# A change to a kernel

A Trainium2 kernel in raw Bass. Each change is traced through the code before it is run; then its result is given, and at the end why.

## The inputs

From the reference program:

~~~python
D_MODEL = 1024
BATCH = 1
SEQ = 512
DEPTH = 2
GRID_W = 64
CTX_LEN = 256
EPS = 1e-6
RET_HEADS = 8
RET_DV = D_MODEL // RET_HEADS
RET_DK = RET_DV // 2
RET_CHUNK = 128
ROPE_BASE = 10000.0
CONF_WIDTH = D_MODEL // 2
CONF_TAPS = 31
HY_WIDTH = D_MODEL // 2
HY_ORDER = 2
HY_SHORT_TAPS = 3
HY_BANDS = 16
HY_EMB = 2 * HY_BANDS + 1
HY_HIDDEN = 64
HY_DECAY_SHORT_PCT = 0.3
HY_DECAY_LONG_PCT = 1.5
HY_DECAY_TARGET = 1e-2
PEER_HEADS = 8
PEER_NKEYS = 128
PEER_EXPERTS = PEER_NKEYS * PEER_NKEYS
PEER_DKEY = D_MODEL // PEER_HEADS
PEER_TOPK = 16
PEER_TOKEN_BLOCK = 128
N_BRANCH = 3
OFF_Q = 0
OFF_K = OFF_Q + RET_HEADS * RET_DK
OFF_V = OFF_K + RET_HEADS * RET_DK
OFF_G = OFF_V + RET_HEADS * RET_DV
OFF_CONF = OFF_G + RET_HEADS * RET_DV
OFF_HY = OFF_CONF + 2 * CONF_WIDTH
OFF_GATE = OFF_HY + (HY_ORDER + 1) * HY_WIDTH
IN_COLS = OFF_GATE + N_BRANCH * D_MODEL
kernel_name = "hybrid_retention_conformer_hyena_peer_dit"
~~~

The reference program's inputs, by name, type and shape:

~~~text
x: float32 [1, 512, 1024]
c: float32 [1, 1024]
ctx: float32 [1, 256, 1024]
c_ctx: float32 [1024]
ada_w: float32 [2, 1024, 6144]
ada_b: float32 [2, 6144]
norm1_g: float32 [2, 1024]
norm2_g: float32 [2, 1024]
w_in: float32 [2, 1024, 8704]
ret_decay_logit: float32 [2, 2, 8]
ret_gn_g: float32 [2, 1024]
w_br_ret: float32 [2, 1024, 1024]
conf_dw_w: float32 [2, 31, 512]
conf_dw_b: float32 [2, 512]
conf_ln_g: float32 [2, 512]
conf_ln_b: float32 [2, 512]
w_br_conf: float32 [2, 512, 1024]
hy_short_w: float32 [2, 3, 1536]
hy_short_b: float32 [2, 1536]
hy_w1: float32 [2, 33, 64]
hy_b1: float32 [2, 64]
hy_freq: float32 [2, 64]
hy_w2: float32 [2, 64, 64]
hy_b2: float32 [2, 64]
hy_w3: float32 [2, 64, 2048]
hy_b3: float32 [2, 2048]
hy_bias: float32 [2, 2, 512]
w_br_hy: float32 [2, 512, 1024]
w_out: float32 [2, 1024, 1024]
peer_wq: float32 [2, 1024, 1024]
peer_keys: float32 [2, 8, 2, 128, 64]
peer_u: float32 [2, 16384, 1024]
peer_v: float32 [2, 16384, 1024]
final_g: float32 [1024]
~~~

## The kernel

This version passes the check below. Parts that the changes do not touch are left out, as marked.

~~~python
import math
from contextlib import ExitStack
import numpy as np
import concourse.bass as bass
from concourse import mybir
F32 = mybir.dt.float32
U32 = mybir.dt.uint32
F32R = mybir.dt.float32r
BF16 = mybir.dt.bfloat16
ALU = mybir.AluOpType
ACT = mybir.ActivationFunctionType
AX = mybir.AxisListType
ds = bass.ds
P = 128
D = 1024
KC = D // P
SEQ, CTX = 512, 256
# ... lines 18 to 21 left out
TAPS, HALF = 31, 15
# ... lines 23 to 38 left out
        self.sem = stack.enter_context(nc.semaphore(name))
        self.base = 0
    def at(self, n):
        return n + self.base
    def add(self, n):
        self.base += n
def build(nc, xT, cT, ctxT, final_g, ada, mix, peer_u, peer_uv, peer_rows, peer_v, par, hw1, hw2, hw3, keys, k_mats, k_rope,
          k_dec, k_decc, k_feat_x, k_feat_c, k_win_x, k_win_c, k_dft_x, k_dft_c, out):
    stack = ExitStack()
    with stack:
        M0 = -(-(14208 + NPAR + 267) // 8) * 8
# ... lines 50 to 52 left out
        ps = stack.enter_context(nc.psum_tensor("psum", [P, 8, 512], F32))
        spec_d = nc.dram_tensor("spec_scratch", (2, 2, P, 4 * 2 * 512), F32, kind="Internal").ap()
        gate_d = nc.dram_tensor("gate_scratch", (NK, P, SEQ), F32, kind="Internal").ap()
        ctx_rows_d = nc.dram_tensor("ctx_rows_scratch", (2, P, D), F32, kind="Internal").ap()
        ctx_ids_d = nc.dram_tensor("ctx_ids_scratch", (2, P, P), U32, kind="Internal").ap()
        ctx_gates_d = nc.dram_tensor("ctx_gates_scratch", (2, P, P), F32, kind="Internal").ap()
        def new(name):
            return Count(nc, stack, name)
        loaded = [new(f"weights_loaded_{k}") for k in range(4)]
        blocks_done = new("blocks_done")
        bank_free = new("bank_free")
        gate_ready = new("gate_ready")
        consts_in = new("consts_loaded")
        store_done = new("store_done")
        pe_a, pe_b = new("pe_first"), new("pe_second")
        dve_a, dve_b, dve_c = new("dve_first"), new("dve_second"), new("dve_third")
        act_a, act_b = new("act_first"), new("act_second")
# ... lines 70 to 78 left out
        block_hi, block_lo = new("block_rounded"), new("block_split")
# ... lines 80 to 90 left out
        ctx_in, ctx_free, ctx_gelu = new("ctx_slots_loaded"), new("ctx_rows_free"), new("ctx_gelu_ready")
        ctx_rows_in = [new(f"ctx_rows_loaded_{k}") for k in range(6)]
# ... lines 93 to 111 left out
        ring = area(9216, 4, 1024)
        mats = area(13312, 7, 128)
        ident, rotate, mean_d, mean_c, mean_h, ones, iota = (mats[:, n, :] for n in range(7))
# ... lines 115 to 145 left out
        def block_of(entry):
            kind, l, n = entry
# ... lines 148 to 150 left out
        def load_ahead(eng, n):
            at, j = place[0] + 4, 0
            ahead = order[at:at + n]
            while j < len(ahead):
                kind, l, first = ahead[j]
# ... lines 156 to 191 left out
        def act_round(act, x, hi):
            for kc in range(x.shape[1]):
                act.activation(hi[:, kc, :], x[:, kc, :], ACT.Copy).then_inc(act_a.sem, 1)
        def dve_rest(dve, x, hi, lo, n):
            for kc in range(x.shape[1]):
                dve.wait_ge(act_a.sem, act_a.at(n + kc + 1))
                last = dve.tensor_tensor(lo[:, kc, :], x[:, kc, :], hi[:, kc, :].bitcast(F32), ALU.subtract)
            last.then_inc(dve_a.sem, 1)
        def act_round_block(act, hi2, j, n, k):
            act.wait_ge(loaded[k % 4].sem, loaded[k % 4].at(4 * j + (16 * (k // 4) + 16)))
            act.wait_ge(blocks_done.sem, blocks_done.at(j + (k - 1)))
            act.activation(hi2[:, k % 2, :], ring[:, k % 4, :], ACT.Copy).then_inc(block_hi.sem, 1)
        def dve_rest_block(dve, hi2, n, k):
# ... lines 205 to 219 stand in the diff
                        finish(i, k)
            for k in range(4):
                if k < 3 or more:
                    prepare(n - 4, k + 1)
                finish(n // 4 - 1, k)
        def skewed_after_norm(n, prepare, finish):
            for j in range(n):
                if 2 < j + 1 < n:
                    prepare(4 * ((j + 1) // 4), (j + 1) % 4)
                finish(j // 4, j % 4)
        def pe_split_block(pe, hi2, first, n0, j, k, x, T):
            pe.wait_ge(block_lo.sem, block_lo.at(j + (n0 + k + 1)))
            pe.wait_ge(bank_free.sem, bank_free.at(j + (first + k + 1)))
# ... lines 233 to 237 left out
        def pe_split_linear(pe, hi2, first, n0, n, x, T):
            with pe.Fori(0, n // 4) as i:
                for k in range(4):
                    pe_split_block(pe, hi2, first, n0, 4 * i, k, x, T)
        def pe_linear_after_norm(pe, hi2, n, x, T):
            for j in range(2, n):
                pe_split_block(pe, hi2, 0, 0, 4 * (j // 4), j % 4, x, T)
        ctx_weight = area(M0 + 38312, P)
        ctx_id = area(M0 + 38160, P).bitcast(U32)
# ... lines 247 to 280 stand in the diff
        hidden_made, hidden_reduced, hidden_sine = new("hidden_products_made"), new("hidden_reduced"), new("hidden_sines_ready")
# ... lines 282 to 284 left out
        spec_stored = new("spectra_stored")
# ... lines 286 to 290 left out
        def load_filter_features(dma, s):
            T = T_OF[s]
            k_feat = k_feat_x if s == "X" else k_feat_c
            dma.dma_start(area(M0 + 36096 + (512 if s == "C" else 0), T)[0:EMB, :], k_feat).then_inc(filter_in[0].sem, 16)
# ... lines 295 to 393 left out
                sp.dma_start(res_flat["C"], ctxT).then_inc(consts_in.sem, 16)
# ... lines 395 to 397 left out
            def _(dve):
                dve.memset(eps, EPS)
                dve.memset(lt[:, 0, :], 0.0).then_inc(bank_free.sem, 4)
        def stage_filters(l, seqs):
# ... lines 402 to 409 left out
            parts = area(M0, 2, 2, 512)
# ... lines 411 to 428 left out
            for s in seqs:
                tap_of[s], tile_of[s], turn_of[s] = taps, tiles, turns
                taps, tiles, turns = taps + 4 * nt[s], tiles + nt[s], turns + 2 * nt[s]
            last_seq = seqs[-1]
            with nc.Block() as block:
                @block.sync
                def _(sp):
# ... lines 436 to 441 stand in the diff
                        pool.wait_ge(table_kept.sem, table_kept.at(turn_of[s] + 2 * nt[s]))
                        for o in range(2):
                            pool.dma_start(spec_d[SEG[s], o, :, 0:nt[s] * 1024], flat(a + 3072 + nt[s] * 1024 * o, nt[s] * 1024))\
                                .then_inc(spec_stored.sem, 16)
# ... lines 446 to 542 left out
                def _(act):
# ... lines 544 to 558 left out
                            act.wait_ge(energy_added.sem, energy_added.at(4 * (tile_of[s] + nt[s]) - 2 + 2 * o))
                            act.activation(inv[s][:, o, :], ps[:, 4 + o, :], ACT.Sqrt, scale=0.5, bias=eps).then_inc(root_ready.sem, 1)
# ... lines 561 to 566 stand in the diff
                    if with_ada:
                        act_ada(act, 0)
# ... lines 569 to 595 left out
                def _(dve):
# ... lines 597 to 672 left out
                        scaled(s)
# ... lines 674 to 679 stand in the diff
            for c in filter_in[1:]:
# ... lines 681 to 689 left out
            spec_stored.add(32 * ns)
            logit_flipped.add(1)
            logit_raised.add(1)
            if with_ada:
                consts_in.add(48)
# ... lines 695 to 700 stand in the diff
                @block.scalar
                def _(act):
                    for kc in range(KC):
                        act.activation(dst[:, kc, :], res[s][:, kc, :], ACT.Square).then_inc(act_a.sem, 1)
                    act.wait_ge(pe_a.sem, pe_a.at(1))
                    act.activation(rs, ps[:, 7, 0:T], ACT.Sqrt, bias=eps).then_inc(root_ready.sem, 1)
# ... lines 707 to 715 left out
                def _(pe):
                    for kc in range(KC):
                        pe.wait_ge(act_a.sem, act_a.at(kc + 1))
                        last = pe.matmul(ps[:, 7, 0:T], mean_d, dst[:, kc, :], start=kc == 0, stop=kc == KC - 1)
                    last.then_inc(pe_a.sem, 1)
                @block.vector
                def _(dve):
                    dve.wait_ge(root_ready.sem, root_ready.at(1))
                    dve.reciprocal(rs, rs)
                    dve.drain()
                    for kc in range(KC):
                        dve.tensor_tensor(dst[:, kc, :], res[s][:, kc, :], rs, ALU.mult).then_inc(dve_a.sem, 1)
            act_a.add(KC)
# ... lines 729 to 738 stand in the diff
                        act.activation(dst[:, kc, :], res[s][:, kc, :], ACT.Square).then_inc(chunk_summed.sem, 1)
                    for k in range(2):
                        act_round_block(act, hi2, 0, 0, k)
                    act.wait_ge(pe_a.sem, pe_a.at(1))
                    act.activation(rs, ps[:, 7, 0:T], ACT.Sqrt, bias=eps).then_inc(root_ready.sem, 1)
                    if after_filters:
                        act.wait_ge(spec_stored.sem, spec_stored.at(0))
                    for kc in range(KC):
                        act.wait_ge(root_inverted.sem, root_inverted.at(kc + 1))
                        for to in (hi, dst):
                            last = act.activation(to[:, kc, :], x[:, kc, :], ACT.Identity,
                                                  scale=amp[:, 2 * norm + SEG[s], kc:kc + 1],
                                                  bias=mod[:, 24 * norm + kc, SEG[s]:SEG[s] + 1])
                        last.then_inc(chunk_kept.sem, 1)
                    act_round_block(act, hi2, 0, 0, 2)
                @block.tensor
                def _(pe):
                    def product(k, kc):
# ... lines 757 to 766 stand in the diff
                        last = product(0, kc)
# ... lines 768 to 771 left out
                @block.vector
# ... lines 773 to 778 stand in the diff
                    dve.reciprocal(rs, rs)
# ... lines 780 to 782 left out
                    for kc in range(KC):
                        if kc + 2 < KC:
                            scaled(kc + 2)
                        dve.wait_ge(chunk_kept.sem, chunk_kept.at(kc + 1))
# ... lines 787 to 794 stand in the diff
            T = T_OF[s]
# ... lines 796 to 822 left out
        def stage_project(s, m, full, beside=None):
            T, nt = m["T"], m["nt"]
            n_qk = 8 if full else 4
            total = 44 if full else 12
            off = 0 if full else 4
            tmp = area(m["ret"], 4, T)
# ... lines 829 to 859 stand in the diff
                    with pe.Fori(0, 2) as i:
                        for k in range(4):
                            pe.wait_ge(loaded[k].sem, loaded[k].at(16 * i + (4 * n_qk + 16)))
                            pe.wait_ge(bank_free.sem, bank_free.at(4 * i + (n_qk + k + 1)))
# ... lines 864 to 871 left out
                def _(act):
                    def rounder(first, n0):
                        return lambda j, k: act_round_block(act, hi2, j + first, n0, k)
                    def sigmoid(first):
                        def finish(i, k):
                            act.wait_ge(blocks_done.sem, blocks_done.at(4 * i + (first + k + 1)))
                            act.wait_ge(bank_free.sem, bank_free.at(4 * i + (first + k + 1)))
                            act.activation(tmp[:, k, :], ps[:, k, 0:T], ACT.Sigmoid).then_inc(gate_ready.sem, 1)
# ... lines 880 to 887 stand in the diff
                        glu = sigmoid(24)
                        skewed(act, 8, rounder(24, 16), lambda i, k: glu(i, k) if k % 2 else None, True, True)
                        skewed(act, 12, rounder(32, 24), nothing, True, False)
                @block.vector
                def _(dve):
                    def rest(n0):
                        return lambda j, k: dve_rest_block(dve, hi2, j + n0, k)
                    def keep_qk(i, k):
                        dve.wait_ge(blocks_done.sem, blocks_done.at(4 * i + (k + 1)))
                        dve.tensor_copy(qk[:, ds(4 * T * i + (off + k) * T, T)], ps[:, k, 0:T]).then_inc(bank_free.sem, 1)
                    def keep_v(i, k):
                        dve.wait_ge(blocks_done.sem, blocks_done.at(4 * i + (n_qk + k + 1)))
# ... lines 900 to 902 left out
                        dve.scalar_tensor_tensor(v[:, :, ds(4 * P * i + k * P, P)], head_sum[:, k % 2].unsqueeze(2).broadcast_to([P, nt, P]),
                                                 -1.0 / DV, x, ALU.mult, ALU.add).then_inc(bank_free.sem, 1)
                    def keep_g(i, k):
                        dve.wait_ge(gate_ready.sem, gate_ready.at(4 * i + (k + 1)))
                        dve.tensor_tensor(g[:, ds(4 * T * i + k * T, T)], ps[:, k, 0:T], tmp[:, k, :], ALU.mult)\
                           .then_inc(bank_free.sem, 1)
                    cp_flat = m["cp"].rearrange("p a b -> p (a b)")
                    cstep = T + 2 * HALF
                    def keep_glu(i, k):
                        if k % 2:
                            dve.wait_ge(gate_ready.sem, gate_ready.at(2 * i + (8 + (k + 1) // 2)))
                            dve.tensor_tensor(cp_flat[:, ds(2 * cstep * i + (k // 2) * cstep + HALF, T)],
# ... lines 915 to 957 stand in the diff
                        dve.tensor_copy(ctx_v, v)
# ... lines 959 to 969 stand in the diff
        def stage_rope(m):
            a = m["rest"]
            cos, sin, t = area(a, 512), area(a + 512, 512), area(a + 1024, 2, 512)
            qk = m["qk"]
            with nc.Block() as block:
                @block.sync
                def _(sp):
                    sp.dma_start(cos, k_rope[0]).then_inc(consts_in.sem, 16)
                    sp.dma_start(sin, k_rope[1]).then_inc(consts_in.sem, 16)
                @block.tensor
                def _(pe):
                    for n in range(8):
                        if n >= 2:
                            pe.wait_ge(dve_a.sem, dve_a.at(n - 1))
                        pe.matmul(ps[:, n % 2, :], rotate, qk[:, n * 512:(n + 1) * 512], start=True, stop=True)\
                          .then_inc(pe_a.sem, 1)
# ... lines 986 to 998 left out
        def stage_retention(s, m):
# ... lines 1000 to 1015 left out
            rs = area(a + 1024, T)
# ... lines 1017 to 1030 left out
            with nc.Block() as block:
                @block.sync
                def _(sp):
                    sp.dma_start(lag, k_dec).then_inc(consts_in.sem, 16)
                    sp.dma_start(decc.rearrange("p a b -> p (a b)"), k_decc).then_inc(consts_in.sem, 16)
# ... lines 1036 to 1085 left out
                def _(pe):
                    def score(i):
                        c, j = divmod(i, NJ)
                        kind, jt = tiles[j]
# ... lines 1090 to 1243 left out
                def _(sp):
                    sp.dma_start(m["fwd"].rearrange("p a b c -> p (a b c)"), m["k_dft"][0]).then_inc(consts_in.sem, 16)
                    load_ahead(sp, 16)
# ... lines 1247 to 1307 left out
                            dve.scalar_tensor_tensor(hs[:, c, :], m["hp"][:, c, tap:tap + T], short_w[:, tap * 12 + c:tap * 12 + c + 1],
                                                     hs[:, c, :], ALU.mult, ALU.add)
                    for c in range(CT4):
                        dve.tensor_scalar(hc[:, c, :], m["cp"][:, c, 0:T], w[:, c * TAPS:c * TAPS + 1], b[:, c:c + 1], ALU.mult, ALU.add)
# ... lines 1312 to 1364 left out
                    def keep(u):
                        act.wait_ge(pe_a.sem, pe_a.at(u + 1))
                        for b in range(ne):
                            last = act.activation(ztm[:, 2 * b:2 * b + 2, half(u)], ps[:, b, :].rearrange("p (n c) -> p n c", c=256), ACT.Copy)
                        last.then_inc(act_a.sem, 1)
# ... lines 1370 to 1385 left out
                def _(sp):
                    sp.dma_start(m["hp_flat"][:, 0:nt * 1024], spec_d[SEG[s], 0, :, 0:nt * 1024]).then_inc(gates_in[0].sem, 16)
                    sp.dma_start(inv.rearrange("p a b c -> p (a b c)"), k_dft[1]).then_inc(consts_in.sem, 16)
                    sp.dma_start(spec[1][0], spec_d[SEG[s], 1, :, 0:2048]).then_inc(gates_in[1].sem, 16)
                    if ne > 1:
                        sp.wait_ge(spectrum_read.sem, spectrum_read.at(1))
                        sp.dma_start(spec[1][1], spec_d[SEG[s], 1, :, 2048:4096]).then_inc(gates_in[0].sem, 16)
# ... lines 1393 to 1508 left out
        def stage_merge_others(s, m):
# ... lines 1510 to 1514 left out
            u_hi, u_lo, hi2 = m["merge_split"]
            hc_hi, hc_lo, z_hi, z_lo = m["branch_split"]
            with nc.Block() as block:
                @block.sync
                def _(sp):
                    load_ahead(sp, 24)
                @block.tensor
                def _(pe):
                    def merge_block(i, n):
                        k, c, kind = n % 4, n // 3, n % 3
# ... lines 1525 to 1548 left out
                def _(act):
                    def gate(i, n):
                        if n % 3 < 2:
                            c, kind = n // 3, n % 3
# ... lines 1553 to 1592 left out
        def stage_linear(s, x, split, evacuate, after_norm=False):
            T = T_OF[s]
            x_hi, x_lo, hi2 = split
            with nc.Block() as block:
                @block.sync
                def _(sp):
                    load_ahead(sp, 8)
                @block.tensor
                def _(pe):
                    if after_norm:
                        pe_linear_after_norm(pe, hi2, 8, (x_hi, x_lo), T)
                    else:
                        pe.wait_ge(dve_a.sem, dve_a.at(1))
                        pe_split_linear(pe, hi2, 0, 0, 8, (x_hi, x_lo), T)
                @block.scalar
                def _(act):
                    if after_norm:
                        skewed_after_norm(8, lambda j, k: act_round_block(act, hi2, j, 0, k), lambda i, k: None)
                        return
                    act_round(act, x, x_hi)
                    skewed(act, 8, lambda j, k: act_round_block(act, hi2, j, 0, k), lambda i, k: None, False, False)
                @block.vector
                def _(dve):
                    def keep(i, k):
                        dve.wait_ge(blocks_done.sem, blocks_done.at(4 * i + (k + 1)))
                        evacuate(dve, i, k).then_inc(bank_free.sem, 1)
# ... lines 1619 to 1632 left out
            def add(dve, i, k):
                x = res_flat[s][:, ds(4 * T * i + k * T, T)]
                gate = mod_flat[:, ds(8 * i + (2 * (16 + k) + SEG[s]), 1)]
                return dve.scalar_tensor_tensor(x, ps[:, k, 0:T], gate, x, ALU.mult, ALU.add)
            stage_linear(s, m["merged"], m["merge_split"], add)
        def mixer(l, s):
# ... lines 1639 to 1645 stand in the diff
                stage_norm_split("C", 0, late_ctx["u"], area(late_ctx["rest"], CTX), area(M0 + 18552, KC, CTX),
                                 late_ctx["project_split"])
                stage_project("C", late_ctx, False)
# ... lines 1649 to 1656 left out
        ht = {"X": area(M0, KC, SEQ), "C": area(M0 + 4096, KC, CTX)}
# ... lines 1658 to 1663 left out
        HALVED = 1
# ... lines 1665 to 1673 stand in the diff
        fold = area(8128, P // 2)
        def slot_gate(l):
            return area(M0 + 37888, P // 2, 3) if l == HALVED else area(M0 + 37888, P, 2)
        def stage_select(l, s, with_ada):
# ... lines 1678 to 1681 left out
            CHUNKS = 32
# ... lines 1683 to 1691 left out
            total = area(small + 3328, 8)
# ... lines 1693 to 1712 left out
            with nc.Block() as block:
# ... lines 1714 to 1743 left out
                def _(pe):
# ... lines 1745 to 1757 left out
                    def gates(t, n):
# ... lines 1759 to 2008 left out
        u_lo = [split_tensor(f"u_lo_{k}", at, 1, 1024) for k, at in enumerate((6144, 8192))]
# ... lines 2010 to 2019 left out
        rows = [area(M0 + 2048 * q, 2 * D) for q in range(6)]
        dense_rows = [area(M0 + 1024 * q, D) for q in range(DENSE)]
        match_halves = nc.alloc_sbuf_tensor_at("match_halves", [P, 16, TOPK, TOPK], BF16, offset=sb_at + 4 * (M0 + 8192))[:, :, :, :]
# ... lines 2023 to 2055 stand in the diff
            twice = area(M0 + 4096, KC, 2, P // 2)
            with nc.Block() as block:
                if two:
                    @block.sync
                    def _(sp):
                        sp.dma_start(row_id[1], ctx_ids_d[0]).then_inc(ctx_in.sem, 16)
                        sp.dma_start(gate_in, ctx_gates_d[0]).then_inc(ctx_in.sem, 16)
                        for half in range(2):
                            sp.wait_ge(gate_stored[half].sem, gate_stored[half].at(0))
                        sp.dma_start(h_rows[1], ctx_rows_d[0]).then_inc(ctx_in.sem, 16)
                        sp.wait_ge(ctx_in.sem, ctx_in.at(48))
# ... lines 2067 to 2120 left out
        def stage_experts(l):
# ... lines 2122 to 2125 left out
            gates = slot_gate(l).rearrange("p a g -> p (a g)")
# ... lines 2127 to 2144 left out
            with nc.Block() as block:
# ... lines 2146 to 2177 left out
                def _(pool):
                    for q in range(NK * 3 // 2 if halved else NK * 2):
                        if q >= NBUF:
                            pool.wait_ge(rows_free.sem, rows_free.at(q - NBUF + 1))
                        at = ids[:, q:q + 1] if halved else row_id[q % 2][:, q // 2:q // 2 + 1]
                        pool.indirect_dma_start(rows[q % NBUF], None, peer_uv, bass.IndirectOffsetOnAxis(ap=at, axis=0))\
                            .then_inc(rows_in[q % NBUF].sem, 16)
# ... lines 2185 to 2267 left out
                def _(dve):
# ... lines 2269 to 2287 left out
                    def dots(b, k):
# ... lines 2289 to 2332 left out
        def stage_merge_experts(l):
            parts = [("X", dense_rows + o_rows[0:1])]
# ... lines 2335 to 2339 left out
                    def _(sp):
                        load_filter_weights(sp, l + 1)
                        load_filter_features(sp, "X")
                        load_filter_heads(sp, l + 1)
                        load_filter_tables(sp, "X")
                @block.scalar
                def _(act):
                    for q in range(DENSE):
                        act.activation(dense_rows[q], ps[:, 2 * q:2 * q + 2, :].rearrange("p a b -> p (a b)"), ACT.Copy)\
                           .then_inc(act_a.sem, 1)
# ... lines 2350 to 2374 left out
                        dve.tensor_copy(late_gate, mod[:, 40:48, SEG["C"]])
# ... lines 2376 to 2381 left out
                def _(pe):
                    for kc in range(KC):
                        pe.transpose(ps[:, kc, 0:P], ctx_out[:, kc * P:(kc + 1) * P], ident).then_inc(pe_a.sem, 1)
                @block.vector
                def _(dve):
                    for kc in range(KC):
                        dve.wait_ge(pe_a.sem, pe_a.at(kc + 1))
                        x = res["C"][:, kc, P:CTX]
                        dve.scalar_tensor_tensor(x, ps[:, kc, 0:P], late_gate[:, kc:kc + 1], x, ALU.mult, ALU.add)
            pe_a.add(KC)
        def choose(l, s):
            stage_norm_split(s, 1, ht[s], area(small, T_OF[s]), area(M0 + 16384, KC, T_OF[s]), query_split[s])
            def keep(dve, i, k):
                T = T_OF[s]
                return dve.tensor_copy(qp[:, ds(4 * T * i + k * T, T)], ps[:, k, 0:T])
# ... lines 2397 to 2402 left out
        for l in range(DEPTH):
            last = l == DEPTH - 1
            stage_filters(l, ["X"] if last else ["C", "X"])
# ... lines 2406 to 2412 stand in the diff
        m = both["X"]
        stage_norm("X", 2, m["u"], area(m["rest"], SEQ))
        with nc.Block() as block:
            @block.sync
            def _(sp):
                sp.dma_start(out, m["u"].rearrange("p a b -> p (a b)")).then_inc(store_done.sem, 16)
                sp.wait_ge(store_done.sem, store_done.at(16))
# ... lines 2420 to 2428 left out
def _constants():
# ... lines 2430 to 2447 left out
    for s, L in (("x", SEQ), ("c", CTX)):
# ... lines 2449 to 2462 left out
        back = np.stack([tab[0::2], tab[1::2]]).transpose(3, 0, 2, 1)
# ... lines 2464 to 2466 left out
def kernel(x, c, ctx, c_ctx, ada_w, ada_b, norm1_g, norm2_g, w_in, ret_decay_logit, ret_gn_g, w_br_ret, conf_dw_w,
# ... lines 2468 to 2471 left out
    A = np.asarray
    x, c, ctx, c_ctx, w_in = A(x), A(c), A(ctx), A(c_ctx), A(w_in)
    mix, par, keys = [], [], []
    for l in range(DEPTH):
        wb = _blocks(w_in[l])
        ret, conf_hy = _blocks(w_br_ret[l]), _blocks(np.concatenate([A(w_br_conf[l]), A(w_br_hy[l])], 0))
# ... lines 2478 to 2494 left out
        parts = dict(n1=_chunks(norm1_g[l]), n2=_chunks(norm2_g[l]), ada_b=_chunks(ada_b[l]), gn=_chunks(ret_gn_g[l]),
# ... lines 2496 to 2525 left out
~~~

## The check

Each version is built for the chip and then run in the instruction-level simulator with its race detector on. The run must end, and the outputs must be finite and agree with the reference within bounds. A version can fail by a data race, a semaphore race, a deadlock, NaN or inf, wrong values, a read of memory that it has not written, or a refusal by the build. The simulator fills memory that was never written with NaN and refuses most reads of bytes that still belong to an earlier tile. The race detector takes semaphore waits and drains, with what follows from them, as order. Queue order serves between TensorE's matmuls and transposes, except in the row-tile case below; on another engine it does not order a compute instruction's write after an earlier compute instruction's read, whatever the distance. It also counts as data races, when nothing orders them, two engines on one PSUM bank and 32-partition quadrant, reads included; two matmuls from different row tiles of one tiling mode into one bank and quadrant; and two Pool instructions in which different Q7 cores both read or both write the same 16 partitions, the cores being counted from each operand's start partition. A wait on an engine's compute instruction covers its earlier compute instructions. Most reads of SBUF or PSUM bytes last written under another tensor's name are refused, padding included.

## Change 1, to the kernel above

~~~diff
--- before.py
+++ after.py
@@ -205,15 +205,10 @@
             dve.wait_ge(block_hi.sem, block_hi.at(n + (k + 1)))
             dve.tensor_tensor(ring_lo[:, k % 4, :], ring[:, k % 4, :], hi2[:, k % 2, :].bitcast(F32), ALU.subtract)\
                .then_inc(block_lo.sem, 1)
-        def skewed(eng, n, prepare, finish, begun, more, unrolled=False):
+        def skewed(eng, n, prepare, finish, begun, more):
             if not begun:
                 prepare(0, 0)
-            if unrolled:
-                for i in range(n // 4 - 1):
-                    for k in range(4):
-                        prepare(4 * i, k + 1)
-                        finish(i, k)
-            elif n > 4:
+            if n > 4:
                 with eng.Fori(0, n // 4 - 1) as i:
                     for k in range(4):
                         prepare(4 * i, k + 1)
@@ -247,34 +242,53 @@
         ctx_gate = area(M0 + 38032, P)
         ctx_h = area(M0 + 37008, D)
         ctx_out = area(8192, D)
-        def gather_ctx(pool, table, bufs, first, end, freed=0):
-            for q in range(end - first):
-                if q >= len(bufs):
-                    pool.wait_ge(ctx_free.sem, ctx_free.at(freed + q - len(bufs) + 1))
-                pool.indirect_dma_start(bufs[q % len(bufs)], None, table,
-                                        bass.IndirectOffsetOnAxis(ap=ctx_id[:, first + q:first + q + 1], axis=0))\
-                    .then_inc(ctx_rows_in[q % len(bufs)].sem, 16)
-        def rows_landed(dve, bufs, start, q, before):
-            k = (q - start) % len(bufs)
-            turns = (q - start) // len(bufs) + 1 + len(range(k, start, len(before or bufs)))
-            dve.wait_ge(ctx_rows_in[k].sem, ctx_rows_in[k].at(16 * turns))
-            return bufs[k]
-        def ctx_dots(dve, bufs, start, first, end, before=None):
+        FIRST_ROWS = 5
+        NORM_ROWS = {"dots": 2, "adds": 3}
+        LATE_ROWS = {"dots": 24, "adds": 32}
+        first_bufs = [area(M0 + 12800 + 1024 * k, D) for k in range(3)] + [area(M0 + 16384 + 1024 * k, D) for k in range(2)]
+        ring_bufs = [area(M0 + 20600 + 1024 * k, D) for k in range(6)]
+        late_bufs = {"dots": [area(M0 + 18552 + 1024 * k, D) for k in range(2)],
+                     "adds": [area(6144, D), area(7168, D)] + [area(M0 + 18552 + 1024 * k, D) for k in range(2)]}
+        first_rows_in = [new(f"first_ctx_rows_loaded_{k}") for k in range(FIRST_ROWS)]
+        def ctx_place(kind, q):
+            late = P - LATE_ROWS[kind]
+            if q < FIRST_ROWS:
+                return first_bufs[q], first_rows_in[q], 1
+            if q < late:
+                k = (q - FIRST_ROWS) % 6
+                return ring_bufs[k], ctx_rows_in[k], (q - FIRST_ROWS) // 6 + 1
+            n = len(late_bufs[kind])
+            k = (q - late) % n
+            return late_bufs[kind][k], ctx_rows_in[k], (q - late) // n + 1 + len(range(k, late - FIRST_ROWS, 6))
+        def gather_ctx(pool, kind, first, end):
+            late = P - LATE_ROWS[kind]
+            table = peer_v if kind == "adds" else peer_rows
             for q in range(first, end):
-                x = rows_landed(dve, bufs, start, q, before)
-                dve.tensor_tensor_reduce(x, x, ctx_h, 1.0, 0.0, ALU.mult, ALU.add, ctx_weight[:, q:q + 1]).then_inc(ctx_free.sem, 1)
-        def ctx_adds(dve, bufs, start, first, end, before=None):
+                to, landed, _ = ctx_place(kind, q)
+                back = 6 if q < late else len(late_bufs[kind])
+                if q - back >= (FIRST_ROWS if q < late else late):
+                    pool.wait_ge(ctx_free.sem, ctx_free.at(q - back + 1))
+                pool.indirect_dma_start(to, None, table, bass.IndirectOffsetOnAxis(ap=ctx_id[:, q:q + 1], axis=0))\
+                    .then_inc(landed.sem, 16)
+        def ctx_rows(dve, kind, first, end):
             for q in range(first, end):
-                x = rows_landed(dve, bufs, start, q, before)
-                dve.drain()
-                dve.scalar_tensor_tensor(ctx_out, x, ctx_weight[:, q:q + 1], ctx_out, ALU.mult, ALU.add).then_inc(ctx_free.sem, 1)
-        def shares(total, parts, first=0):
-            at = [first + total * n // parts for n in range(parts + 1)]
-            return list(zip(at, at[1:]))
-        def counted_ctx(bufs, n):
-            for k in range(len(bufs)):
-                ctx_rows_in[k].add(16 * len(range(k, n, len(bufs))))
-            ctx_free.add(n)
+                x, landed, turns = ctx_place(kind, q)
+                dve.wait_ge(landed.sem, landed.at(16 * turns))
+                if kind == "dots":
+                    last = dve.tensor_tensor_reduce(x, x, ctx_h, 1.0, 0.0, ALU.mult, ALU.add, ctx_weight[:, q:q + 1])
+                else:
+                    dve.drain()
+                    last = dve.scalar_tensor_tensor(ctx_out, x, ctx_weight[:, q:q + 1], ctx_out, ALU.mult, ALU.add)
+                last.then_inc(ctx_free.sem, 1)
+        def counted_ctx(kind):
+            late = P - LATE_ROWS[kind]
+            for c in first_rows_in:
+                c.add(16)
+            for k in range(6):
+                ctx_rows_in[k].add(16 * len(range(k, late - FIRST_ROWS, 6)))
+            for k in range(len(late_bufs[kind])):
+                ctx_rows_in[k].add(16 * len(range(k, P - late, len(late_bufs[kind]))))
+            ctx_free.add(P)
         filter_in = [new("filter_weights_loaded"), new("filter_window_loaded"), new("filter_dft_loaded")]
         cond_in, cond_silu, ada_begun = new("condition_loaded"), new("condition_sigmoid"), new("ada_operands_ready")
         par_in, logit_flipped, logit_raised = new("parameters_loaded"), new("logits_flipped"), new("logits_raised")
@@ -436,6 +450,9 @@
                     if with_ada:
                         load_ahead(sp, 48)
                         sp.wait_ge(consts_in.sem, consts_in.at(48))
+                    else:
+                        sp.dma_start(ctx_id, ctx_ids_d[1]).then_inc(ctx_in.sem, 16)
+                        sp.dma_start(ctx_gate, ctx_gates_d[1]).then_inc(ctx_in.sem, 16)
                 @block.gpsimd
                 def _(pool):
                     for s in seqs:
@@ -561,6 +578,8 @@
                     if with_ada:
                         act.wait_ge(cond_in.sem, cond_in.at(32))
                         act.activation(cs_sig, cs, ACT.Sigmoid).then_inc(cond_silu.sem, 1)
+                    else:
+                        act.activation(ctx_weight, ctx_weight, ACT.Gelu_apprx_tanh).then_inc(ctx_gelu.sem, 1)
                     act_decays(act)
                     for i in range(ns):
                         sine(0, i)
@@ -674,6 +693,11 @@
                     if with_ada:
                         dve_ada(dve)
                         dve.drain()
+                    else:
+                        dve.memset(ctx_out, 0.0)
+                        dve.wait_ge(ctx_in.sem, ctx_in.at(32))
+                        dve.wait_ge(ctx_gelu.sem, ctx_gelu.at(1))
+                        dve.tensor_tensor(ctx_weight, ctx_weight, ctx_gate, ALU.mult)
                     dve_modulation(dve)
             par_in.add(16)
             filter_in[0].add(16 * (3 + ns))
@@ -695,6 +719,9 @@
                 cond_in.add(32)
                 cond_silu.add(2)
                 counted_ada()
+            else:
+                ctx_in.add(32)
+                ctx_gelu.add(1)
         def stage_norm(s, norm, dst, rs):
             T = T_OF[s]
             with nc.Block() as block:
@@ -729,10 +756,24 @@
             root_ready.add(1)
             pe_a.add(1)
             dve_a.add(KC)
-        def stage_norm_split(s, norm, dst, rs, x, split, after_filters=False):
+        def stage_norm_split(s, norm, dst, rs, x, split, after_filters=False, beside=None):
             T = T_OF[s]
             hi, lo, hi2 = split
             with nc.Block() as block:
+                if beside == "dots":
+                    @block.sync
+                    def _(sp):
+                        for t in range(2):
+                            sp.dma_start(ctx_ids_d[t], ctx_ids[t]).then_inc(store_done.sem, 16)
+                            sp.dma_start(ctx_gates_d[t], ctx_gates[t]).then_inc(store_done.sem, 16)
+                        sp.wait_ge(store_done.sem, store_done.at(64))
+                if beside:
+                    @block.gpsimd
+                    def _(pool):
+                        gather_ctx(pool, beside, 0, FIRST_ROWS + 3)
+                        if after_filters:
+                            pool.wait_ge(spec_stored.sem, spec_stored.at(0))
+                        gather_ctx(pool, beside, FIRST_ROWS + 3, FIRST_ROWS + 6)
                 @block.scalar
                 def _(act):
                     for kc in range(KC):
@@ -757,10 +798,18 @@
                         c = slice(kc * P, (kc + 1) * P)
                         return pe_products(pe, ps[:, k, 0:T], (hi2[:, k, c], ring_lo[:, k, c]), (hi[:, kc, :], lo[:, kc, :]),
                                            kc == 0, kc == KC - 1)
+                    def turn_ctx(t):
+                        for kc in range(KC):
+                            last = pe.transpose(ps[:, 2 + 2 * t + kc // 4, (kc % 4) * P:(kc % 4 + 1) * P], ht["C"][:, kc, P * t:P * t + P], ident)
+                        last.then_inc(pe_b.sem, 1)
+                    if beside == "dots":
+                        turn_ctx(1)
                     for kc in range(KC):
                         pe.wait_ge(chunk_summed.sem, chunk_summed.at(kc + 1))
                         last = pe.matmul(ps[:, 7, 0:T], mean_d, dst[:, kc, :], start=kc == 0, stop=kc == KC - 1)
                     last.then_inc(pe_a.sem, 1)
+                    if beside == "dots":
+                        turn_ctx(0)
                     pe.wait_ge(block_lo.sem, block_lo.at(2))
                     for kc in range(KC):
                         pe.wait_ge(chunk_split.sem, chunk_split.at(kc + 1))
@@ -773,6 +822,12 @@
                 def _(dve):
                     def scaled(kc):
                         dve.tensor_tensor(x[:, kc, :], res[s][:, kc, :], rs, ALU.mult).then_inc(root_inverted.sem, 1)
+                    if beside == "dots":
+                        dve.wait_ge(pe_b.sem, pe_b.at(1))
+                        dve.tensor_copy(ctx_h, ps[:, 4:6, :].rearrange("p a b -> p (a b)"))
+                        dve.drain()
+                    if beside:
+                        ctx_rows(dve, beside, 0, NORM_ROWS[beside])
                     for k in range(2):
                         dve_rest_block(dve, hi2, 0, k)
                     dve.wait_ge(root_ready.sem, root_ready.at(1))
@@ -787,8 +842,14 @@
                         dve.tensor_tensor(lo[:, kc, :], dst[:, kc, :], hi[:, kc, :].bitcast(F32), ALU.subtract)\
                            .then_inc(chunk_split.sem, 1)
                     dve_rest_block(dve, hi2, 0, 2)
+                    if beside == "dots":
+                        dve.wait_ge(pe_b.sem, pe_b.at(2))
+                        dve.tensor_copy(ctx_turned, ps[:, 2:4, :].rearrange("p a b -> p (a b)"))
             root_ready.add(1)
             pe_a.add(1)
+            if beside == "dots":
+                pe_b.add(2)
+                store_done.add(64)
             for c in (chunk_summed, root_inverted, chunk_kept, chunk_split):
                 c.add(KC)
         def places(s):
@@ -829,31 +890,23 @@
             qk, v, g = m["qk"], m["v"], m["g"]
             u_hi, u_lo, hi2 = m["project_split"]
             head_sum = lt[:, 3:5, 0:nt]
-            bufs = [area(M0 + 20600 + 1024 * k, D) for k in range(6)]
-            late = [area(m["ret"] + 1024 * k, D) for k in range(2)]
-            if beside == "adds":
-                late = [area(6144, D), area(7168, D)] + late
-            table = peer_v if beside == "adds" else peer_rows
-            LATE = 30 if beside == "adds" else 14
-            EARLY = P - LATE
-            parts_of = shares(24, 8) + shares(40, 8, 24) + shares(24, 8, 64) + shares(EARLY - 88, 8, 88) + shares(LATE, 12, EARLY)
+            deal = {"dots": [1, 2, 3, 3, 3, 2, 3, 3] + [5, 5, 5, 5, 4, 4, 4, 3] + [3, 3, 3, 3, 3, 2, 3, 3] + 8 * [3] + 12 * [2],
+                    "adds": [1, 2, 3, 2, 3, 2, 3, 3] + [4, 5, 4, 5, 4, 4, 4, 3] + [3, 2, 3, 2, 3, 2, 3, 2]
+                    + [3, 3, 2, 3, 3, 3, 2, 2] + 8 * [3] + [2, 2, 2, 2]}.get(beside, [])
             with nc.Block() as block:
                 @block.sync
                 def _(sp):
-                    if beside:
-                        sp.dma_start(ctx_id, ctx_ids_d[1]).then_inc(ctx_in.sem, 16)
-                        if beside == "adds":
-                            sp.dma_start(ctx_gate, ctx_gates_d[1]).then_inc(ctx_in.sem, 16)
-                        else:
-                            sp.dma_start(ctx_h, ctx_rows_d[1]).then_inc(ctx_in.sem, 16)
+                    if beside == "dots":
+                        sp.dma_start(ctx_rows_d[0], ctx_turned).then_inc(store_done.sem, 16)
                     load_ahead(sp, total)
                 if beside:
+                    assert sum(deal) + NORM_ROWS[beside] == P and sum(deal[32:]) == LATE_ROWS[beside]
                     @block.gpsimd
                     def _(pool):
-                        pool.wait_ge(ctx_in.sem, ctx_in.at(32))
-                        gather_ctx(pool, table, bufs, 0, EARLY)
-                        pool.wait_ge(bank_free.sem, bank_free.at(32 + (5 if beside == "adds" else 4)))
-                        gather_ctx(pool, table, late, EARLY, P, EARLY)
+                        late = P - LATE_ROWS[beside]
+                        gather_ctx(pool, beside, FIRST_ROWS + 6, late)
+                        pool.wait_ge(bank_free.sem, bank_free.at(32 + 4))
+                        gather_ctx(pool, beside, late, P)
                 @block.tensor
                 def _(pe):
                     pe_linear_after_norm(pe, hi2, n_qk, (u_hi, u_lo), T)
@@ -880,8 +933,21 @@
                         return finish
                     def nothing(i, k):
                         pass
-                    if beside == "adds":
-                        act.activation(ctx_weight, ctx_weight, ACT.Gelu_apprx_tanh).then_inc(ctx_gelu.sem, 1)
+                    if beside:
+                        for k in range(3, 8):
+                            act_round_block(act, hi2, 0, 0, k)
+                        if beside == "dots":
+                            act.wait_ge(store_done.sem, store_done.at(16))
+                        for k in range(2):
+                            act.wait_ge(loaded[k].sem, loaded[k].at(16 * 4 + 16))
+                            act.activation(hi2[:, k, :], ring[:, k, :], ACT.Copy).then_inc(block_hi.sem, 1)
+                        gates = sigmoid(16)
+                        for k in range(28):
+                            if k < 8 or k < 16 and k % 2:
+                                gates(k // 4, k % 4)
+                            if k + 2 < 28:
+                                act_round_block(act, hi2, 16, 8, k + 2)
+                        return
                     skewed_after_norm(n_qk, rounder(0, 0), nothing)
                     if full:
                         skewed(act, 8, rounder(16, 8), sigmoid(16), False, True)
@@ -915,43 +981,53 @@
                                               ps[:, k - 1, 0:T], tmp[:, k, :], ALU.mult).then_inc(bank_free.sem, 2)
                     hp_flat = m["hp"].rearrange("p a b -> p (a b)")
                     hstep = T + 2
-                    def with_ctx(keep, first):
-                        def finish(i, k):
-                            keep(i, k)
-                            at, end = parts_of[first + 4 * i + k]
-                            work = ctx_adds if beside == "adds" else ctx_dots
-                            if first < 32:
-                                work(dve, bufs, 0, at, end)
-                            else:
-                                work(dve, late, EARLY, at, end, bufs)
-                        return finish if beside else keep
                     def keep_hp(i, k):
                         dve.wait_ge(blocks_done.sem, blocks_done.at(4 * i + (32 + k + 1)))
                         dve.tensor_copy(hp_flat[:, ds(4 * hstep * i + k * hstep + 1, T)], ps[:, k, 0:T]).then_inc(bank_free.sem, 1)
+                    def edges(x, width):
+                        dve.memset(x[:, :, 0:width], 0.0)
+                        dve.memset(x[:, :, width + T:], 0.0)
+                    def blocks_with_rows():
+                        at = NORM_ROWS[beside]
+                        for j in range(44):
+                            n = j % 4
+                            if j < 8:
+                                keep_qk(j // 4, n)
+                            elif j < 16:
+                                keep_v(j // 4 - 2, n)
+                            elif j < 24:
+                                keep_g(j // 4 - 4, n)
+                            elif j < 32:
+                                keep_glu(j // 4 - 6, n)
+                            else:
+                                keep_hp(j // 4 - 8, n)
+                            first = min(deal[j], 1)
+                            ctx_rows(dve, beside, at, at + first)
+                            if 1 <= j < 6:
+                                dve_rest_block(dve, hi2, 0, j + 2)
+                            elif 14 <= j < 42:
+                                dve_rest_block(dve, hi2, 8, j - 14)
+                            ctx_rows(dve, beside, at + first, at + deal[j])
+                            at += deal[j]
+                            if j == 23:
+                                edges(m["cp"], HALF)
+                            if j == 31:
+                                dve.drain()
+                                edges(m["hp"], 1)
                     if beside:
-                        dve.wait_ge(ctx_in.sem, ctx_in.at(32))
-                    if beside == "adds":
-                        dve.memset(ctx_out, 0.0)
-                        dve.wait_ge(ctx_gelu.sem, ctx_gelu.at(1))
-                        dve.tensor_tensor(ctx_weight, ctx_weight, ctx_gate, ALU.mult)
-                        dve.drain()
-                    skewed_after_norm(n_qk, rest(0), with_ctx(keep_qk, 0))
-                    if beside:
-                        for n in range(8):
-                            with_ctx(keep_v, 8)(n // 4, n % 4)
+                        blocks_with_rows()
                     else:
+                        skewed_after_norm(n_qk, rest(0), keep_qk)
                         with dve.Fori(0, 2) as i:
                             for k in range(4):
                                 keep_v(i, k)
-                    if full:
-                        dve.memset(m["cp"][:, :, 0:HALF], 0.0)
-                        dve.memset(m["cp"][:, :, HALF + T:], 0.0)
-                        skewed(dve, 8, rest(8), with_ctx(keep_g, 16), False, True, beside)
-                        skewed(dve, 8, rest(16), with_ctx(keep_glu, 24), True, True, beside)
-                        dve.drain()
-                        dve.memset(m["hp"][:, :, 0:1], 0.0)
-                        dve.memset(m["hp"][:, :, T + 1:], 0.0)
-                        skewed(dve, 12, rest(24), with_ctx(keep_hp, 32), True, False, beside)
+                    if full and not beside:
+                        edges(m["cp"], HALF)
+                        skewed(dve, 8, rest(8), keep_g, False, True)
+                        skewed(dve, 8, rest(16), keep_glu, True, True)
+                        dve.drain()
+                        edges(m["hp"], 1)
+                        skewed(dve, 12, rest(24), keep_hp, True, False)
                     if s == "C":
                         dve.drain()
                         dve.tensor_copy(ctx_k, qk[:, 4 * T:8 * T].rearrange("p (a b) -> p a b", b=T))
@@ -959,11 +1035,9 @@
             if full:
                 gate_ready.add(12)
             if beside:
-                ctx_in.add(32)
-                counted_ctx(bufs, EARLY)
-                counted_ctx(late, LATE)
-            if beside == "adds":
-                ctx_gelu.add(1)
+                counted_ctx(beside)
+            if beside == "dots":
+                store_done.add(16)
             block_hi.add(total - 8)
             block_lo.add(total - 8)
             streamed(total, total)
@@ -1639,7 +1713,7 @@
             m = both[s]
             beside = None if s == "C" else "dots" if l < DEPTH - 1 else "adds"
             stage_norm_split(s, 0, m["u"], area(M0 + 8192, T_OF[s]), area(M0 + 8704, KC, T_OF[s]), m["project_split"],
-                             s == "C" or l > 0)
+                             s == "C" or l > 0, beside)
             stage_project(s, m, True, beside)
             if beside == "adds":
                 stage_merge_ctx()
@@ -1665,9 +1739,9 @@
         TD_OF = [TD if l != HALVED else TD - P // 2 for l in range(DEPTH)]
         row_id = [area(7808 + 128 * g, P).bitcast(U32) for g in range(2)]
         gate_in = area(M0 + 38144, P)
-        ctx_ids = [area(M0 + 128 * t, P).bitcast(U32) for t in range(2)]
-        ctx_gates = [area(M0 + 256 + 128 * t, P) for t in range(2)]
-        ctx_turned = area(M0 + 1024, 2, D)
+        ctx_ids = [area(M0 + 19576, P).bitcast(U32), ctx_id]
+        ctx_gates = [area(M0 + 19704 + 128 * t, P) for t in range(2)]
+        ctx_turned = area(M0 + 18552, D)
         row_ids = area(7808, P // 2, 3).bitcast(U32)
         half_ids, half_gates = area(M0 + 38160, P).bitcast(U32), area(M0 + 38312, P)
         half_ids_in, half_gates_in = area(8000, P // 2).bitcast(U32), area(8064, P // 2)
@@ -2023,33 +2097,6 @@
         top_halves = nc.alloc_sbuf_tensor_at("top_halves", [P, 2, 8, TOPK], BF16, offset=sb_at + 4 * (small + 512))[:, :, :, :]
         query_split = {s: (split_tensor("q_hi" + s, M0 + 6144, KC, T_OF[s]), split_tensor("q_lo" + s, at, KC, T_OF[s]),
                            split_tensor("q_ring_hi" + s, M0 + 10240, 2, 1024)) for s, at in (("X", M0 + 12288), ("C", M0 + 8192))}
-        def stage_park():
-            x = ht["C"]
-            with nc.Block() as block:
-                @block.tensor
-                def _(pe):
-                    for t in range(2):
-                        for kc in range(KC):
-                            last = pe.transpose(ps[:, 2 * t + kc // 4, (kc % 4) * P:(kc % 4 + 1) * P], x[:, kc, P * t:P * t + P], ident)
-                        last.then_inc(pe_a.sem, 1)
-                @block.scalar
-                def _(act):
-                    for t in range(2):
-                        act.wait_ge(pe_a.sem, pe_a.at(t + 1))
-                        act.activation(ctx_turned[:, t, :], ps[:, 2 * t:2 * t + 2, :].rearrange("p a b -> p (a b)"), ACT.Copy)\
-                           .then_inc(act_a.sem, 1)
-                @block.sync
-                def _(sp):
-                    for t in range(2):
-                        sp.dma_start(ctx_ids_d[t], ctx_ids[t]).then_inc(store_done.sem, 16)
-                        sp.dma_start(ctx_gates_d[t], ctx_gates[t]).then_inc(store_done.sem, 16)
-                    for t in range(2):
-                        sp.wait_ge(act_a.sem, act_a.at(t + 1))
-                        sp.dma_start(ctx_rows_d[t], ctx_turned[:, t, :]).then_inc(store_done.sem, 16)
-                    sp.wait_ge(store_done.sem, store_done.at(96))
-            pe_a.add(2)
-            act_a.add(2)
-            store_done.add(96)
         def stage_split(l):
             two = l != HALVED
             T = TD_OF[l]
@@ -2406,7 +2453,6 @@
             if not last:
                 mixer(l, "C")
                 choose(l, "C")
-                stage_park()
             mixer(l, "X")
             choose(l, "X")
             experts(l)
~~~

### Trace

1. Hunks in order.
- `skewed` loses its `unrolled` path.
- `gather_ctx`/`rows_landed`/`shares` become `ctx_place`, `ctx_rows` and per-kind `counted_ctx`. Five first buffers get their own semaphores, six ring buffers use `ctx_rows_in[0..5]`, and late buffers reuse `ctx_rows_in[0..1]` (dots) or `[0..3]` (adds).
- `stage_filters` without ada loads `ctx_id` and `ctx_gate`, applies Gelu and gate to `ctx_weight`, zeroes `ctx_out`, and adds `ctx_in` 32 and `ctx_gelu` 1.
- `stage_norm_split` gains `beside`: id/gate stores, 11 gathers, transposes into banks 2-5, and 2 or 3 rows.
- `stage_project` gains `deal`, an unrolled DVE order, an Act order, and a late gather behind `bank_free.at(32 + 4)`.
- `mixer` passes `beside`. `ctx_ids`, `ctx_gates` and `ctx_turned` move. `stage_park` goes.

2. Do the row counts close? For dots the groups of `deal` sum to 20, 35, 23, 24 and 24, total 126; plus 2 is 128, and the last twelve give 24. For adds: 19, 33, 20, 21, then 24 + 8 = 32, total 125; plus 3 is 128. Both asserts hold. Rows before block 32 are 104 and 96, equal to `late`.

3. Transposes in the norm: `turn_ctx(1)` fills banks 4 and 5, and DVE waits `pe_b.at(1)` before `ctx_h`. `turn_ctx(0)` fills 2 and 3, copied after `pe_b.at(2)`. The mean uses bank 7 and the printed products banks 0 and 1. No two engines share a bank unordered. Could `ht["C"]` (M0+4096..6144) be overwritten while `turn_ctx(0)` reads it? The addresses of `m["u"]` and the split tensors are left out, so this stays open.

4. Parked data: SP waits `store_done.at(64)` in the norm; the stage adds 64. In project, SP stores `ctx_turned` (M0+18552..19576), and Act waits `store_done.at(16)` before any sigmoid writes `tmp`, which the old late buffers place at the same `m["ret"]`. The stage adds 16. Only `ctx_rows_d[0]` is needed by `stage_split`, and it holds tile 0. The waits removed with `stage_park` are thus replaced.

5. Act and block semaphores: Act rounds blocks 3..7, then two with `loaded[k].at(80)`. Block 16 is the fifth use of slot 0, so 80 is right. They drop the direct `blocks_done` wait, and the body of `load_ahead` that would supply it is left out. DVE already passes block 14 before writing `ring_lo` for k=0. Later rounds wait `blocks_done.at(16 + k - 1)`. The total is 3 + 5 + 2 + 26 = 36, matching `total - 8` with 44. DVE makes blocks 3..7 after j=1..5, and 28 blocks after j=14..41, each two blocks ahead of PE. No cycle appears there.

6. Buffer reuse: rows 0..4 are consumed by j=1 (2 in the norm, 1 at j=0, 2 at j=1). Row 11 waits `ctx_free.at(6)`, so the landed wait on it orders DVE after those reads. Ring buffer gathers wait for row q-6. The hp edges follow a `dve.drain()` at j=31, after all early rows. These orders hold.

7. Filters: Gelu reads `ctx_weight`, and DVE waits `ctx_gelu.at(1)` and `ctx_in.at(32)` before the multiply. Whether the filters use `ctx_out`, `ctx_gate` or `ctx_id` bytes is not printed. No fault can be drawn from that.

8. Now the semaphore reuse at the late gather. Are all ring gathers on `ctx_rows_in[0]` and `[1]` known to have landed before the late gathers increment them? `gather_ctx(pool, beside, 0..)` issues ring rows up to `late - 1`, then Pool waits `bank_free.at(36)`. PE's wait `j + (first + k + 1)` shows an initial credit of 4, so 36 means 32 evacuations. `keep_glu` for block 31 does `then_inc(bank_free.sem, 2)` and brings it to 36.

9. Dots at that point: `keep_glu(7 - 6 = 1, 3)` runs before the rows of j=31. `deal[31]` is 3, so rows 0..100 are consumed (104 - 3 = 101 rows). Rows 101, 102 and 103 remain. `(101 - 5) % 6 = 0`, `(102 - 5) % 6 = 1`, `(103 - 5) % 6 = 2`. Row 101 is on `ctx_rows_in[0]` and row 102 on `[1]`, neither yet waited for by anyone. Pool needs only `ctx_free.at(98)` to issue row 103, then passes the bank wait.

10. Row 104 goes to late slot 0 with `ctx_rows_in[0]`, row 105 to slot 1 with `[1]`. The `ctx_free` guard begins at q=106, since `q - back >= late`. So rows 101 and 104 can be in flight on one semaphore. DVE's wait for row 101 is `at(16 * 17)`, as `(101 - 5) // 6 + 1 = 17`. Row 104's sixteen increments can help fill it. The Trainium skill, on DMA, says two in-flight DMAs sharing a semaphore can pass the wait before the first has fully landed, and that one queue gives no completion order.

11. Is the same true of adds? `late` is 96 and `deal[31]` is 2, so rows 94 and 95 remain. `(95 - 5) % 6 = 0`, and row 96 uses `ctx_rows_in[0]` too. Again the `bank_free` wait does not cover it.

12. Did the old code share this? Old dots had EARLY 114 and last share 110..113, on semaphores 2..5 under `q % 6`, while late used 0 and 1: clear. Old adds had last share 96 and 97 on 0 and 1, with late on 0..3, and waited `32 + 5`, one DVE block later, after those rows. The new `32 + 4` in adds and the new residues of the last share in dots remove both protections.

13. Weighing: the first certain fault is in the layer-0 X projection. DVE's wait for row 101 on `ctx_rows_in[0]` can be met by row 104's increments, and no printed wait orders the two. The unprinted areas of steps 3, 5 and 7 are lesser doubts. The forecast is a semaphore race.

Verdict before the run: it fails with a semaphore race (chance of passing: 6 in 100).

### Result

The version failed with a semaphore race.

~~~text
SemaphoreRace: DVE (I-6946) waits for semaphore $167 ctx_rows_loaded_0 >= 272, which can be met by Pool (I-5943) (incremented it to 272) and also by Pool (I-5955) (incremented it to 288): on hardware the wait may pass after either.
~~~

## Trying a fix

Steps 8 to 11 found this fault. On `ctx_rows_loaded_0`, I-5943 (272) is row 101 and I-5955 (288) is row 104; I-6946 is DVE's wait for row 101. Pool's late gathers must follow all ring-row waits; `bank_free.at(32 + 5)` supplies that for dots and adds alike.

~~~diff
--- before.py
+++ after.py
@@ -906,5 +906,5 @@
                         late = P - LATE_ROWS[beside]
                         gather_ctx(pool, beside, FIRST_ROWS + 6, late)
-                        pool.wait_ge(bank_free.sem, bank_free.at(32 + 4))
+                        pool.wait_ge(bank_free.sem, bank_free.at(32 + 5))
                         gather_ctx(pool, beside, late, P)
                 @block.tensor
~~~

Count 37 comes from `keep_hp` of block 32, which DVE issues after every row before `late`, so each wait on a shared semaphore precedes the late increments. No cycle arises: that evacuation comes before the first late row, and PE needs no late row for it. The patch changes no count and no space. The main risk is a second fault behind this one, likely in left-out areas such as `m["u"]` or the filter scratch. Chance of passing: 72 in 100.

The patched version passed the check.

The pass confirms that one later evacuation orders both kinds; it was not run on a chip. The patch cures the fault, but gives up the overlap of late gathers with the last ring share and block 32's evacuation. "all ring-row waits" is too wide: of the rows whose waits may still be ahead at count 36, only rows 101 and 102 in dots, and only row 95 in adds, share a semaphore with late rows. Keeping 36 and adding `ctx_free.at(103)` for dots and `ctx_free.at(96)` for adds would be narrower, untested.

## Why change 1 failed

The message names the wait for 272, which counts row 101's increments but not row 104's. An increment that a wait did not count is safe when it is ordered after the wait, or after the increments that the wait counted; row 104's increments were ordered after neither. Before the change, the residues in "dots" and the later `bank_free` wait in "adds" kept them apart.

A chip could be harmed (not run). The Trainium skill's page on DMA states that two in-flight DMAs on one semaphore can fill the count before the first has fully landed, so DVE could read stale parts of row 101.

The trace in hindsight. Steps 8 to 10 decided it. Recounted, these hold: both `deal` sums, 101 rows consumed before the last share, and the guard starting at row 106.

Step 11's second fault is real by the code: in "adds", rows 95 and 96 share `ctx_rows_in[0]`. It was not reported, and the patched version removes it by the same line. Step 12 holds as well.

Steps 3, 5 and 7 left doubts on unprinted lines. The patched version keeps those lines and passes, which settles them for the check only.

To carry over. When a change re-deals DMA gathers over buffers, list for each semaphore the last transfer of the old group and the first of the new, and find what orders the new transfer's increments after the wait for the old transfer, or after the old transfer's own increments. Either order is enough. A wait on a different event, such as `bank_free` here, must be recounted against the new deal.
